# A change to a kernel

A Trainium2 kernel in Tile for eight cores. Each change is traced through the code before it is run; then its result is given, and at the end why.

## The inputs

From the reference program:

~~~python
D_MODEL = 1024
BATCH = 1
SEQ = 2048
DEPTH = 1
MIX_WIDTH = D_MODEL
WIDTH_A = MIX_WIDTH // 2
WIDTH_B = MIX_WIDTH - WIDTH_A
HEADS_A = 4
HEAD_DIM_A = WIDTH_A // HEADS_A
GROUPS_B = 4
CHUNK = 128
CONV_K = 3
PLE_DIM = 256
EPS = 1e-6
SPLITS = [WIDTH_A, WIDTH_A, WIDTH_A, WIDTH_B, WIDTH_B, WIDTH_B, WIDTH_B]
PROJ_WIDTH = sum(SPLITS)
kernel_name = "hybrid_sgu_shortconv_ple_trunk"
_drawn_inputs = setup_float32
def setup_float32(seed: int = 0) -> dict:
    key = jax.random.key(0)
    ks = jax.random.split(key, 16)
    f32 = jnp.float32
    x = jax.random.normal(ks[0], (BATCH, SEQ, D_MODEL), f32)
    p = jax.random.normal(ks[1], (DEPTH, BATCH, SEQ, PLE_DIM), f32)
    norm_g = 1.0 + 0.02 * jax.random.normal(ks[2], (DEPTH, D_MODEL), f32)
    w_in = jax.random.normal(ks[3], (DEPTH, D_MODEL, PROJ_WIDTH), f32) * D_MODEL ** -0.5
    ln_v_g = 1.0 + 0.02 * jax.random.normal(ks[4], (DEPTH, WIDTH_A), f32)
    ln_v_b = 0.02 * jax.random.normal(ks[5], (DEPTH, WIDTH_A), f32)
    w_s = 0.5 * jax.random.normal(ks[6], (DEPTH, HEADS_A, CHUNK, CHUNK), f32) * CHUNK ** -0.5
    b_s = 1.0 + 0.1 * jax.random.normal(ks[7], (DEPTH, HEADS_A, CHUNK), f32)
    conv_w = jax.random.normal(ks[8], (DEPTH, WIDTH_B, CONV_K), f32) * CONV_K ** -0.5
    w_out = jax.random.normal(ks[9], (DEPTH, MIX_WIDTH, D_MODEL), f32) * MIX_WIDTH ** -0.5
    ple_norm_g = 1.0 + 0.02 * jax.random.normal(ks[10], (DEPTH, D_MODEL), f32)
    w_ple_gate = jax.random.normal(ks[11], (DEPTH, D_MODEL, D_MODEL), f32) * D_MODEL ** -0.5
    w_ple_proj = 0.5 * jax.random.normal(ks[12], (DEPTH, PLE_DIM, D_MODEL), f32) * PLE_DIM ** -0.5
    final_g = 1.0 + 0.02 * jax.random.normal(ks[13], (D_MODEL,), f32)
    return {"x": x, "p": p, "norm_g": norm_g, "w_in": w_in, "ln_v_g": ln_v_g,
            "ln_v_b": ln_v_b, "w_s": w_s, "b_s": b_s, "conv_w": conv_w,
            "w_out": w_out, "ple_norm_g": ple_norm_g, "w_ple_gate": w_ple_gate,
            "w_ple_proj": w_ple_proj, "final_g": final_g}
def setup_float32(seed=0):
    import zlib
    import numpy as np
    out = dict(_drawn_inputs(seed))
    spreads = {}
    factors = {'norm_g': 3.172,
     'ln_v_g': 64.0,
     'ln_v_b': 64.0,
     'ple_norm_g': 64.0,
     'final_g': 7.519,
     'p': 7.726,
     'b_s': 5.361,
     'w_ple_gate': 8.0,
     'w_ple_proj': 7.731}
    for name, (base, spread) in spreads.items():
        noise = np.random.default_rng([zlib.crc32(name.encode()), seed]).standard_normal(out[name].shape)
        drawn = base * np.exp(spread * noise) if base else spread * noise
        out[name] = __import__('jax').numpy.asarray(drawn.astype(out[name].dtype))
    for name, factor in factors.items():
        out[name] = (out[name] * factor).astype(out[name].dtype)
    return out
def setup_inputs():
    return {k: jnp.asarray(v).astype(jnp.bfloat16) for k, v in setup_float32(0).items()}
~~~

## The kernel

This version passes the check below.

~~~python
import concourse.bass as bass
from concourse import mybir
from concourse.masks import make_identity
from concourse.libnrt import PhysicalAddress, logical_to_physical_core_id, get_dma_mask_from_physical
BF = mybir.dt.bfloat16
F32 = mybir.dt.float32
F32R = mybir.dt.float32r
ALU = mybir.AluOpType
ACT = mybir.ActivationFunctionType
EPS = 1e-6
ENG = mybir.EngineType
POOL = [ENG.Pool]
STEPS = [(0, 2), (64, 2), (128, 2), (192, 4), (224, 4)]
PARTS = [2, 4, 4, 2, 4]
ORDER = """
    ca0 um0 um1 cb0 cc0 p0 x10 ca1 pc0 sq0 t0 ca2 xt0 cb1 r20 cb2 rt20 pw20 cc1 da0 x11 sq1 t1 db0 xt1 cc2
    sg0 da1 x12 gp0 sq2 r21 t2 x20 db1 rt21 xt2 q30 pw21 xf0 r30 p1 sg1 rt30 pw30 r22 da2 pc1 rt22 mi0 pw22
    gp1 sd0 db2 x21 xf1 q31 p2 sg2 r31 ca3 pc2 rt31 pw31 cb3 gp2 cc3 mi1 ca4 x22 sd1 cb4 x13 q32 xf2 t3 p3
    sq3 xt3 r32 cc4 pc3 rt32 r23 da3 pw32 x14 rt23 db3 sq4 pw23 mi2 t4 sd2 r24 sg3 p4 xt4 rt24 pc4 gp3 da4
    pw24 x23 db4 xf3 q33 r33 sg4 rt33 pw33 gp4 x24 mi3 q34 xf4 sd3 r34 rt34 pw34 mi4 sd4
""".split()
def input_shard_spec():
    rows = ("core_a", "core_b", "hbm")
    return {"x": (None, rows, None), "p": (None, None, rows, None)}
def kernel(tc, ins, outs):
    nc = tc.nc
    with (
        tc.sbuf_pool(name="const", bufs=1) as cp,
        tc.sbuf_pool(name="work", bufs=2) as wp,
        tc.psum_pool(name="ps", bufs=6) as pp,
        tc.psum_pool(name="pt", bufs=2) as pt,
    ):
        Kernel(tc, ins, outs, cp, wp, pp, pt).run()
def eight(mask):
    bits = [b for b in range(16) if mask >> b & 1]
    return sum(1 << b for b in bits[:8])
class Kernel:
    def __init__(self, tc, ins, outs, cp, wp, pp, pt):
        self.tc, self.nc, self.ins, self.out = tc, tc.nc, ins, outs[0]
        self.cp, self.wp, self.pp, self.pt = cp, wp, pp, pt
    def run(self):
        nc, tc, cp = self.nc, self.tc, self.cp
        self.warm = cp.tile([128, 512], BF, name="warm")
        nc.vector.memset(self.warm[:], 0.0)
        self.ident = cp.tile([128, 128], BF, name="ident")
        make_identity(nc, self.ident[:])
        self.nhalf = cp.tile([128, 1], F32, name="nhalf")
        nc.gpsimd.memset(self.nhalf[:], -0.5)
        self.halo = cp.tile([128, 8, 2], BF, name="halo")
        nc.gpsimd.memset(self.halo[:], 0.0)
        self.rcs = [cp.tile([128, 8, 1024 // g], BF, name=f"rc{s}") for s, (_, g) in enumerate(STEPS)]
        with tc.manual_schedule(engines={ENG.Activation, ENG.SP}):
            self.loads()
        with tc.collective(
            replica_groups=[list(range(8))], shared_outs=[self.halo[:], *[t[:] for t in self.rcs]],
            sems=2 + sum(PARTS),
        ) as cc:
            self.cc = cc
            with tc.manual_schedule(engines={ENG.PE, ENG.Activation, ENG.DVE, ENG.Pool}):
                self.norm_and_v()
                self.send_halo()
                self.value_norm()
                self.branch_b()
                self.branch_a()
            with tc.manual_schedule(engines={ENG.PE, ENG.Activation, ENG.DVE, ENG.Pool, ENG.SP}):
                self.tail()
            self.store_all()
    def loads(self):
        nc, cp, ins = self.nc, self.cp, self.ins
        x = ins["x"]
        sp = nc.sync
        def tile(name, shape, dt=BF):
            t = cp.tile(shape, dt, name=name)
            setattr(self, name, t)
            return t
        self.xs = [cp.tile([128, 1024], BF, name=f"xs{n}") for n in range(2)]
        cst = tile("cst", [128, 128])
        nc.scalar.dma_start(out=cst[0:8, :], in_=ins["norm_g"][0].rearrange("(k p) -> k p", p=128))
        nc.scalar.preload_act_table_set("sigmoid_and_others")
        for n in range(2):
            sp.dma_start(out=self.xs[n][:], in_=x[0, 128 * n : 128 * n + 128, :])
        w_ap = ins["w_in"][0].rearrange("(k p) n -> p k n", p=128)
        w_v = tile("w_v", [128, 8, 512])
        for q in range(4):
            sp.dma_start(out=w_v[:, 2 * q : 2 * q + 2, :], in_=w_ap[:, 2 * q : 2 * q + 2, 512:1024])
        self.w_cols = {}
        def load_w(nm, off, q):
            t = cp.tile([128, 8, 256], BF, name=f"w_{nm}{q}")
            self.w_cols[nm, q] = t
            sp.dma_start(out=t[:], in_=w_ap[:, :, off + 256 * q : off + 256 * q + 256])
        load_w("gb", 2048, 0)
        load_w("zb", 3072, 0)
        load_w("gb", 2048, 1)
        load_w("zb", 3072, 1)
        ws_sb = tile("ws_sb", [128, 4, 128])
        sp.dma_start(out=ws_sb[:], in_=ins["w_s"][0].rearrange("h t s -> t h s"))
        bs_bc = tile("bs_bc", [128, 512])
        sp.dma_start(out=bs_bc[:], in_=ins["b_s"].rearrange("o h t -> o (h t)").broadcast_to([128, 512]))
        cst2 = tile("cst2", [128, 128])
        cwr = tile("cwr", [128, 384])
        sp.dma_start(out=cst2[0:8, :], in_=ins["ple_norm_g"][0].rearrange("(k p) -> k p", p=128))
        sp.dma_start(out=cst2[8:12, :], in_=ins["ln_v_g"][0].rearrange("(k p) -> k p", p=128))
        sp.dma_start(out=cst2[12:16, :], in_=ins["ln_v_b"][0].rearrange("(k p) -> k p", p=128))
        sp.dma_start(out=cwr[0:4, :], in_=ins["conv_w"][0].rearrange("(c p) k -> c (p k)", p=128))
        p_sb = tile("p_sb", [128, 2, 256])
        for two in ((("gc", 2560), ("h", 1536)), (("za", 1024), ("u", 0))):
            for q in range(2):
                for nm, off in two:
                    load_w(nm, off, q)
            if two[0][0] == "gc":
                sp.dma_start(out=p_sb[:], in_=ins["p"][0, 0].rearrange("(n p) k -> p n k", p=128))
        w_pp = tile("w_pp", [128, 2, 1024])
        sp.dma_start(out=w_pp[:], in_=ins["w_ple_proj"][0].rearrange("(k p) n -> p k n", p=128))
        w_o = tile("w_o", [128, 8, 1024])
        wo_ap = ins["w_out"][0].rearrange("(k p) n -> p k n", p=128)
        for q in (2, 3, 0, 1):
            sp.dma_start(out=w_o[:, 2 * q : 2 * q + 2, :], in_=wo_ap[:, 2 * q : 2 * q + 2, :])
        self.xr = {}
        self.load_xr(2)
        w_g = tile("w_g", [128, 8, 1024])
        wg_ap = ins["w_ple_gate"][0].rearrange("(k p) n -> p k n", p=128)
        for q in range(4):
            sp.dma_start(out=w_g[:, 2 * q : 2 * q + 2, :], in_=wg_ap[:, 2 * q : 2 * q + 2, :])
        self.load_xr(4)
        self.fgs = {}
        for G in (2, 4):
            R, F = 128 // G, 1024 // G
            self.fgs[G] = cp.tile([128, F], BF, name=f"fg{G}")
            for g in range(G):
                sp.dma_start(
                    out=self.fgs[G][R * g : R * g + R, :],
                    in_=ins["final_g"][None, F * g : F * g + F].broadcast_to([R, F]),
                )
    def load_xr(self, G):
        rows = [r for r, g in STEPS if g == G]
        R, F, lo, hi = 128 // G, 1024 // G, min(rows), max(rows) + 128 // G
        t = self.cp.tile([128, len(rows), F], BF, name=f"xr{G}")
        for g in range(G):
            self.nc.sync.dma_start(
                out=t[R * g : R * g + R, :, :],
                in_=self.ins["x"][0, lo:hi, F * g : F * g + F].rearrange("(s r) f -> r s f", r=R),
            )
        for i, r in enumerate(rows):
            self.xr[r] = t[:, i, :]
    def rsqrt_of(self, ss, scale, out_t):
        t = self.wp.tile([128, 1], F32, name="rs_t", bufs=4)
        self.nc.vector.tensor_scalar(out=t[:], in0=ss, scalar1=scale, scalar2=EPS, op0=ALU.mult, op1=ALU.add)
        self.nc.gpsimd.tensor_tensor(out=out_t[:], in0=t[:], in1=self.nhalf[:], op=ALU.pow)
    def norm_and_v(self):
        nc, cp, wp, pp, pt, ident = self.nc, self.cp, self.wp, self.pp, self.pt, self.ident
        ident32 = cp.tile([128, 128], F32, name="ident32")
        nc.gpsimd.tensor_copy(out=ident32[:], in_=ident[:])
        self.ones = cp.tile([128, 128], BF, name="ones")
        nc.gpsimd.memset(self.ones[:], 1.0)
        ones32 = cp.tile([128, 128], F32R, name="ones32")
        nc.vector.tensor_copy(out=ones32[:], in_=self.ones[:])
        junk = self.junk = cp.tile([128, 1024], BF, name="junk")
        xg = cp.tile([128, 8, 256], BF, name="xg")
        xT = self.xT = cp.tile([128, 8, 258], BF, name="xT")
        g1 = cp.tile([128, 8], F32, name="g1")
        psw = pp.tile([128, 512], F32, name="ps")
        for k in range(5):
            nc.tensor.matmul(psw[:], self.warm[:, 0:128], self.warm[:], start=True, stop=True)
        pg = pt.tile([128, 128], BF, name="tp")
        nc.tensor.transpose(pg[:, 0:8], self.cst[0:8, :], ident[0:8, 0:8])
        nc.vector.tensor_copy(out=g1[:], in_=pg[:, 0:8])
        rs1 = [cp.tile([128, 1], F32, name=f"rs1_{n}") for n in range(2)]
        tps = {}
        def transposes(n, hh):
            pool, nm = (pp, "ps") if n == 0 else (pt, "tp")
            tp = tps[n, hh] = pool.tile([128, 4, 128], BF, name=nm)
            for k in range(4):
                kk = 4 * hh + k
                nc.tensor.transpose(tp[:, k, :], self.xs[n][:, kk * 128 : (kk + 1) * 128], ident[:])
        def square(n):
            ss = wp.tile([128, 1], F32, name="ss")
            nc.scalar.activation(out=junk[:], in_=self.xs[n][:], func=ACT.Square, accum_out=ss[:])
            return ss
        def evac(n, hh):
            nc.vector.tensor_tensor(
                out=xg[:, 4 * hh : 4 * hh + 4, 128 * n : 128 * n + 128], in0=tps[n, hh][:],
                in1=g1[:, 4 * hh : 4 * hh + 4].unsqueeze(2).broadcast_to([128, 4, 128]), op=ALU.mult,
            )
        def diag(n):
            dg = wp.tile([128, 128], F32R, name="dg")
            nc.scalar.activation(out=dg[:], in_=ident32[:], func=ACT.Copy, scale=rs1[n][:])
            return dg
        def scale_mm(dg):
            ps = pp.tile([128, 128], F32, name="ps")
            nc.tensor.matmul(ps[:], ones32[:], dg[:], start=True, stop=True)
            return ps
        def scale_rows(n, ps):
            for hh in range(2):
                eng = nc.vector
                if (n, hh) == (0, 1):
                    eng = nc.gpsimd
                    by = wp.tile([128, 128], F32, name="rsbc")
                    nc.scalar.copy(out=by[:], in_=ps[:])
                    ps = by
                eng.tensor_tensor(
                    out=xT[:, 4 * hh : 4 * hh + 4, 2 + 128 * n : 130 + 128 * n],
                    in0=xg[:, 4 * hh : 4 * hh + 4, 128 * n : 128 * n + 128],
                    in1=ps[:].unsqueeze(1).broadcast_to([128, 4, 128]), op=ALU.mult,
                )
        psv = [pp.tile([128, 512], F32, name="ps") for _ in range(2)]
        def v_mm(n, ks):
            for k in ks:
                nc.tensor.matmul(
                    psv[n][:], xg[:, k, 128 * n : 128 * n + 128], self.w_v[:, k, :], start=(k == 0), stop=(k == 7)
                )
        ss0 = square(0)
        ss1 = square(1)
        transposes(0, 0)
        evac(0, 0)
        transposes(0, 1)
        self.rsqrt_of(ss0[:], 1.0 / 1024, rs1[0])
        evac(0, 1)
        transposes(1, 0)
        evac(1, 0)
        transposes(1, 1)
        self.rsqrt_of(ss1[:], 1.0 / 1024, rs1[1])
        evac(1, 1)
        dg0 = diag(0)
        dg1 = diag(1)
        v_mm(0, range(4))
        psr0 = scale_mm(dg0)
        scale_rows(0, psr0)
        v_mm(1, range(4))
        psr1 = scale_mm(dg1)
        scale_rows(1, psr1)
        v_mm(0, range(4, 8))
        v_mm(1, range(4, 8))
        self.psv, self.rs1 = psv, rs1
    def send_halo(self):
        nc, tc, cc, halo = self.nc, self.tc, self.cc, self.halo
        hs = self.cp.tile([128, 8, 2], BF, name="hs")
        nc.gpsimd.tensor_copy(out=hs[:], in_=self.xT[:, :, 256:258])
        for arm in tc.SwitchCoreId(POOL, n=128):
            r = arm.logical % 8
            base = arm.logical - r
            if r < 7:
                dst = logical_to_physical_core_id(base + r + 1)
                pa = PhysicalAddress.from_phys(dst, node_id=0)
                cc.remote_dma(
                    halo[:], hs[:], remote_sem=cc.sems[0], pid=pa.pnc, routing_id=pa.rid,
                    dma_engine_mask=eight(get_dma_mask_from_physical(int(arm), dst)),
                )
            else:
                cc.wait_entry_barrier(synchronizes=[halo[:]])
            if r > 0:
                m = get_dma_mask_from_physical(logical_to_physical_core_id(base + r - 1), int(arm))
                cc.wait_inc(cc.sems[0], bin(eight(m)).count("1"), acquire=[halo[:]])
    def proj(self, nm, c, hal=False):
        ps = self.pp.tile([128, 258], F32, name="ps")
        o = 0 if hal else 2
        w = 258 - o
        wt = self.w_cols[nm, c // 2]
        for k in range(8):
            self.nc.tensor.matmul(
                ps[:, 0:w], wt[:, k, 128 * (c % 2) : 128 * (c % 2) + 128], self.xT[:, k, o:258],
                start=(k == 0), stop=(k == 7),
            )
        return ps
    def silu_of(self, ps):
        nc, wp = self.nc, self.wp
        sg = wp.tile([128, 256], F32, name="sg")
        nc.scalar.activation(out=sg[:], in_=ps[:, 0:256], func=ACT.Sigmoid)
        zs = wp.tile([128, 256], F32, name="zs", bufs=3)
        nc.vector.tensor_tensor(out=zs[:], in0=ps[:, 0:256], in1=sg[:], op=ALU.mult)
        return zs
    def value_norm(self):
        nc, cp, wp, pp, pt, ident = self.nc, self.cp, self.wp, self.pp, self.pt, self.ident
        self.mixT = cp.tile([128, 8, 256], BF, name="mixT")
        vh, mv, sc = {}, {}, {}
        self.vh = vh
        def v_stats():
            st = [wp.tile([128, 6], F32, name="st") for _ in range(2)]
            va = [wp.tile([128, 1], F32, name="va") for _ in range(2)]
            for n in range(2):
                nc.vector.bn_stats(out=st[n][:], in_=self.psv[n][:])
            for n in range(2):
                mv[n] = wp.tile([128, 2], F32, name="mv")
                nc.vector.bn_aggr(out=mv[n][:], in_=st[n][:])
            for n in range(2):
                rs = self.rs1[n][:]
                nc.vector.tensor_scalar(
                    out=va[n][:], in0=mv[n][:, 1:2], scalar1=rs, scalar2=rs, op0=ALU.mult, op1=ALU.mult
                )
            for n in range(2):
                sc[n] = wp.tile([128, 1], F32, name="rsv")
                self.rsqrt_of(va[n][:], 1.0, sc[n])
        def v_hat(n):
            s = wp.tile([128, 1], F32, name="sc")
            nc.vector.tensor_tensor(out=s[:], in0=sc[n][:], in1=self.rs1[n][:], op=ALU.mult)
            vh[n] = cp.tile([128, 512], BF, name=f"vh{n}")
            nc.vector.tensor_scalar(
                out=vh[n][:], in0=self.psv[n][:], scalar1=mv[n][:, 0:1], scalar2=s[:], op0=ALU.subtract, op1=ALU.mult
            )
        v_stats()
        self.pairs = {}
        for G in (2, 4):
            t = self.pairs[G] = cp.tile([128, 128], F32, name=f"pair{G}")
            nc.gpsimd.memset(t[:], 0.0)
            for g in range(1 - G, G):
                nc.gpsimd.affine_select(
                    out=t[:], in_=t[:], compare_op=ALU.not_equal, fill=1.0 / 1024, base=128 // G * g,
                    pattern=[[-1, 128]], channel_multiplier=1,
                )
        v_hat(0)
        v_hat(1)
    def small_consts(self):
        nc, cp, pt, ident = self.nc, self.cp, self.pt, self.ident
        gl = cp.tile([128, 16], F32, name="gl")
        self.cw = cp.tile([128, 3, 4], F32, name="cw")
        tp = pt.tile([128, 8, 128], BF, name="tp")
        nc.tensor.transpose(tp[:, 0, 0:16], self.cst2[0:16, :], ident[0:16, 0:16])
        for k in range(3):
            nc.tensor.transpose(
                tp[:, 1 + k, 0:4], self.cwr[0:4, :].rearrange("c (p k) -> c k p", k=3)[:, k, :], ident[0:4, 0:4]
            )
        nc.scalar.copy(out=gl[:], in_=tp[:, 0, 0:16])
        nc.scalar.copy(out=self.cw[:], in_=tp[:, 1:4, 0:4])
        self.g2, self.lng, self.lnb = gl[:, 0:8], gl[:, 8:12], gl[:, 12:16]
    def spatial_consts(self):
        nc, cp, pp, pt, ident = self.nc, self.cp, self.pp, self.pt, self.ident
        wsT = self.wsT = cp.tile([128, 4, 128], BF, name="wsT")
        Bm = self.Bm = cp.tile([128, 4, 128], F32, name="Bm")
        for h in range(4):
            nc.gpsimd.affine_select(
                out=self.ws_sb[:, h, :], in_=self.ws_sb[:, h, :], compare_op=ALU.is_ge, fill=0.0, base=0,
                pattern=[[-1, 128]], channel_multiplier=1,
            )
        tp = pt.tile([128, 8, 128], BF, name="tp")
        for h in range(4):
            nc.tensor.transpose(tp[:, h, :], self.ws_sb[:, h, :], ident[:])
        nc.scalar.copy(out=wsT[:], in_=tp[:, 0:4, :])
        def bias():
            ps = pp.tile([128, 4, 128], F32, name="ps")
            nc.tensor.matmul(ps[:], self.ones[:], wsT[:], start=True, stop=True)
            for h in range(4):
                nc.vector.scalar_tensor_tensor(
                    out=Bm[:, h, :], in0=ps[:, h, :], scalar=self.lnb[:, h : h + 1],
                    in1=self.bs_bc[:, 128 * h : 128 * h + 128], op0=ALU.mult, op1=ALU.add,
                )
        return bias
    def branch_a(self):
        nc, wp, pp = self.nc, self.wp, self.pp
        zm = {}
        def z_of(c):
            return self.silu_of(self.proj("za", c))
        def mix(c, zs):
            ps = pp.tile([128, 2, 128], F32, name="ps")
            for n in range(2):
                nc.tensor.matmul(
                    ps[:, n, :], self.vh[n][:, 128 * c : 128 * c + 128], self.wsT[:, c, :], start=True, stop=True
                )
            mx = wp.tile([128, 2, 128], F32, name="mx")
            nc.vector.scalar_tensor_tensor(
                out=mx[:], in0=ps[:], scalar=self.lng[:, c : c + 1],
                in1=self.Bm[:, c, :].unsqueeze(1).broadcast_to([128, 2, 128]), op0=ALU.mult, op1=ALU.add,
            )
            zm[c] = wp.tile([128, 256], F32, name="zm", bufs=2)
            nc.vector.tensor_tensor(
                out=zm[c][:], in0=zs[:], in1=mx[:].rearrange("p a b -> p (a b)"), op=ALU.mult
            )
        def u_of(c):
            ps = self.proj("u", c)
            nc.vector.tensor_tensor(out=self.mixT[:, c, :], in0=ps[:, 0:256], in1=zm[c][:], op=ALU.mult)
        for c in (0, 2):
            zs = [z_of(c), z_of(c + 1)]
            mix(c, zs[0])
            mix(c + 1, zs[1])
            u_of(c)
            if c == 0:
                u_of(1)
        self.last_u = (self.proj("u", 3), zm[3])
    def branch_b(self):
        nc, cp, wp, pt = self.nc, self.cp, self.wp, self.pt
        xT = self.xT
        def gate(c, ps_gb):
            zs = self.silu_of(self.proj("zb", c))
            gz = wp.tile([128, 256], F32, name="gz", bufs=4)
            nc.vector.tensor_tensor(out=gz[:], in0=ps_gb[:, 0:256], in1=zs[:], op=ALU.mult)
            return gz
        def conv(c, gz):
            ps_gc = self.proj("gc", c, True)
            gcs = wp.tile([128, 258], F32, name="gcs")
            nc.scalar.copy(out=gcs[:], in_=ps_gc[:])
            ps_h = self.proj("h", c, True)
            xc = wp.tile([128, 258], F32, name="xc")
            nc.vector.tensor_tensor(out=xc[:], in0=ps_h[:], in1=gcs[:], op=ALU.mult)
            y0 = wp.tile([128, 256], F32, name="y0")
            nc.scalar.activation(out=y0[:], in_=xc[:, 0:256], func=ACT.Copy, scale=self.cw[:, 0, c : c + 1])
            y1 = wp.tile([128, 256], F32, name="y1")
            nc.vector.scalar_tensor_tensor(
                out=y1[:], in0=xc[:, 1:257], scalar=self.cw[:, 1, c : c + 1], in1=y0[:], op0=ALU.mult, op1=ALU.add
            )
            y2 = wp.tile([128, 256], F32, name="y2")
            nc.vector.scalar_tensor_tensor(
                out=y2[:], in0=xc[:, 2:258], scalar=self.cw[:, 2, c : c + 1], in1=y1[:], op0=ALU.mult, op1=ALU.add
            )
            nc.vector.tensor_tensor(out=self.mixT[:, 4 + c, :], in0=y2[:], in1=gz[:], op=ALU.mult)
        gz = []
        for c in (0, 2):
            ps_gb = [self.proj("gb", c), self.proj("gb", c + 1)]
            gz += [gate(c, ps_gb[0]), gate(c + 1, ps_gb[1])]
        self.small_consts()
        nc.gpsimd.tensor_copy(out=xT[:, :, 0:2], in_=self.halo[:])
        for c in range(4):
            conv(c, gz[c])
            if c == 0:
                bias = self.spatial_consts()
            if c == 1:
                bias()
            if c == 2:
                pT = self.pT = cp.tile([128, 2, 256], BF, name="pT")
                tp = pt.tile([128, 8, 128], BF, name="tp")
                for n in range(2):
                    for k in range(2):
                        nc.tensor.transpose(
                            tp[:, 2 * k + n, :], self.p_sb[:, n, 128 * k : 128 * k + 128], self.ident[:]
                        )
                nc.scalar.copy(out=pT[:], in_=tp[:, 0:4, :].rearrange("p (k n) r -> p k (n r)", n=2))
    def send(self, s, last):
        cc = self.cc
        rc, n = self.rcs[s], PARTS[s]
        sems = cc.sems[1 + sum(PARTS[:s]) : 1 + sum(PARTS[: s + 1])]
        w = 128 // n
        for arm in self.tc.SwitchCoreId(POOL, n=128):
            r = arm.logical % 8
            base = arm.logical - r
            for h in range(n):
                part = rc[w * h : w * h + w]
                if r == 0:
                    tot = 0
                    for q in range(1, 8):
                        m = get_dma_mask_from_physical(logical_to_physical_core_id(base + q), int(arm))
                        tot += bin(eight(m)).count("1")
                    cc.wait_inc(sems[h], tot, acquire=[part[:, 1:8, :]])
                else:
                    dst = logical_to_physical_core_id(base)
                    pa = PhysicalAddress.from_phys(dst, node_id=0)
                    cc.remote_dma(
                        part[:, r, :], part[:, 0, :], remote_sem=sems[h], pid=pa.pnc, routing_id=pa.rid,
                        dma_engine_mask=eight(get_dma_mask_from_physical(int(arm), dst)), local_sem=cc.sems[-1],
                    )
            if r > 0:
                cc.wait_inc(cc.sems[-1], 8 * n, acquire_for_writing=[rc[:, 0, :]], block_collective=last)
    def tail(self):
        nc, tc, cc = self.nc, self.tc, self.cc
        cp, wp, pp, pt, ident = self.cp, self.wp, self.pp, self.pt, self.ident
        steps = []
        for s, (r0, G) in enumerate(STEPS):
            d = dict(s=s, r0=r0, G=G, R=128 // G, F=1024 // G, K=8 // G)
            d["x"] = self.xr[r0]
            steps.append(d)
        def groups(d, lhs, rhs, ps, ks, last, first=0):
            R, F = d["R"], d["F"]
            for k in ks:
                for g in range(d["G"]):
                    nc.tensor.matmul(
                        ps[R * g : R * g + R, :], lhs(k), rhs[:, k, F * g : F * g + F], start=(k == first), stop=(k == last),
                    )
        def tile(d, nm, shape, dt=BF, bufs=2):
            d[nm] = wp.tile(shape, dt, name=nm, bufs=bufs)
            return d[nm]
        class Ops:
            pass
        ops = Ops()
        ps_u, zm = self.last_u
        def um_(h):
            hs = slice(128 * h, 128 * h + 128)
            nc.vector.tensor_tensor(out=self.mixT[:, 3, hs], in0=ps_u[:, hs], in1=zm[:, hs], op=ALU.mult)
        def p_(d):
            ps = d["pps"] = pp.tile([128, d["F"]], F32, name="ps")
            groups(d, lambda k: self.pT[:, k, d["r0"] : d["r0"] + d["R"]], self.w_pp, ps, range(2), 1)
        def pc_(d):
            d["pp"] = cp.tile([128, d["F"]], BF, name=f"ppv{d['s']}")
            nc.scalar.copy(out=d["pp"][:], in_=d["pps"][:])
        def c_(d, ks):
            if 4 in ks:
                d["c"] = pp.tile([128, d["F"]], F32, name="ps")
            groups(d, lambda k: self.mixT[:, k, d["r0"] : d["r0"] + d["R"]], self.w_o, d["c"], ks, 3, 4)
        def x1_(d):
            nc.vector.tensor_tensor(
                out=tile(d, "x1", [128, d["F"]], bufs=4)[:], in0=d["c"][:], in1=d["x"], op=ALU.add
            )
        def sq_(d):
            nc.scalar.activation(
                out=self.junk[:, 0 : d["F"]], in_=d["x1"][:], func=ACT.Square,
                accum_out=tile(d, "sq", [128, 1], F32, 4)[:],
            )
        def t_(d):
            tp = d["tp"] = pt.tile([128, 8, 128], BF, name="tp")
            for j in range(d["K"]):
                for o in range(0, 128, d["R"]):
                    nc.tensor.transpose(
                        tp[o : o + d["R"], j, :], d["x1"][:, 128 * j + o : 128 * j + o + d["R"]], ident[:]
                    )
        def xt_(d):
            G, R, K = d["G"], d["R"], d["K"]
            nc.vector.tensor_tensor(
                out=tile(d, "xT", [128, K, G, R], bufs=3)[:], in0=d["tp"][:, 0:K, :].rearrange("p j (g r) -> p j g r", g=G),
                in1=self.g2.rearrange("p (g j) -> p j g", g=G).unsqueeze(3).broadcast_to([128, K, G, R]), op=ALU.mult,
            )
        def r_(d, i):
            ps = d[f"ps{i}"] = pp.tile([128, 1], F32, name="ps")
            sq = d["sq"] if i == 2 else d["sq3"]
            for o in range(0, 128, d["R"]):
                hs = slice(o, o + d["R"])
                nc.tensor.matmul(ps[hs, :], self.pairs[d["G"]][:, hs], sq[:], start=True, stop=True)
        def rt_(d, i):
            t = tile(d, f"rt{i}", [128, 1], F32, 4)
            nc.vector.tensor_scalar(out=t[:], in0=d[f"ps{i}"][:], scalar1=EPS, scalar2=None, op0=ALU.add)
        def pw_(d, i):
            nc.gpsimd.tensor_tensor(
                out=tile(d, f"rs{i}", [128, 1], F32, 4)[:], in0=d[f"rt{i}"][:], in1=self.nhalf[:], op=ALU.pow
            )
        def d_(d, ks):
            if 0 in ks:
                d["d"] = pp.tile([128, d["F"]], F32, name="ps")
            groups(d, lambda k: d["xT"][:, k % d["K"], k // d["K"], :], self.w_g, d["d"], ks, 7)
        def sg_(d):
            nc.scalar.activation(
                out=tile(d, "gt", [128, d["F"]])[:], in_=d["d"][:], func=ACT.Sigmoid, scale=d["rs2"][:]
            )
        def gp_(d):
            nc.vector.tensor_tensor(out=tile(d, "gp", [128, d["F"]])[:], in0=d["gt"][:], in1=d["pp"][:], op=ALU.mult)
        def x2_(d):
            nc.vector.tensor_tensor(out=tile(d, "x2", [128, d["F"]])[:], in0=d["gp"][:], in1=d["x1"][:], op=ALU.add)
        def q3_(d):
            nc.scalar.activation(
                out=self.junk[:, 0 : d["F"]], in_=d["x2"][:], func=ACT.Square,
                accum_out=tile(d, "sq3", [128, 1], F32, 4)[:],
            )
        def xf_(d):
            nc.vector.tensor_tensor(
                out=tile(d, "xf", [128, d["F"]])[:], in0=d["x2"][:], in1=self.fgs[d["G"]][:], op=ALU.mult
            )
        def mi_(d):
            s = d["s"]
            rc = self.rcs[s]
            nc.vector.tensor_scalar(out=rc[:, 0, :], in0=d["xf"][:], scalar1=d["rs3"][:], scalar2=None, op0=ALU.mult)
        stores = self.stores = []
        def sd_(d):
            self.send(d["s"], len(stores) == len(STEPS) - 1)
            stores.append(d)
        for nm in ORDER:
            nm, s = nm[:-1], int(nm[-1])
            d = steps[s]
            if nm == "um":
                um_(s)
            elif nm in ("ca", "cb", "cc"):
                c_(d, {"a": (4, 5, 6, 7), "b": (0, 1, 2), "c": (3,)}[nm[1]])
            elif nm in ("da", "db"):
                d_(d, {"a": range(4), "b": range(4, 8)}[nm[1]])
            elif nm[:-1] in ("r", "rt", "pw"):
                {"r": r_, "rt": rt_, "pw": pw_}[nm[:-1]](d, int(nm[-1]))
            else:
                {
                    "p": p_, "pc": pc_, "x1": x1_, "sq": sq_, "t": t_, "xt": xt_, "sg": sg_, "gp": gp_, "x2": x2_,
                    "q3": q3_, "xf": xf_, "mi": mi_, "sd": sd_,
                }[nm](d)
    def store_all(self):
        nc, tc, stores = self.nc, self.tc, self.stores
        pid = {nc.sync: nc.sync.partition_id(), nc.scalar: nc.scalar.partition_id()}
        last = []
        def put(q, out, in_):
            one = q.dma_start(out=out, in_=in_, cond=(pid[q] == 0), cond_hint=True).ins
            if last:
                tc.add_manual_dep(
                    one, last[-1].name,
                    mybir.DependencyInfo(mybir.DependencyClass.NoSync, mybir.DependencyReason.DATA), reason="store order",
                )
            last.append(one)
        def store(d, queues, own):
            G, R, r0 = d["G"], d["R"], d["r0"]
            rc = self.rcs[d["s"]]
            out_v = self.out[0].rearrange("(q w) (g f) -> g w q f", q=8, g=G)
            if own:
                put(queues[0], out_v[:, r0 : r0 + R, 0, :], rc[:, 0, :])
            w = min(R, 128 // PARTS[d["s"]])
            for i, o in enumerate(range(0, 128, w)):
                r = r0 + o % R
                put(queues[i % 2], out_v[o // R, r : r + w, own:8, :], rc[o : o + w, own:8, :])
        for i, d in enumerate(stores):
            store(d, [nc.sync, nc.sync if i < len(stores) - 2 else nc.scalar], i == 1)
~~~

## The check

Each version is built for the chip and then run in the instruction-level simulator with its race detector on. The run must end, and the outputs must be finite and agree with the reference within bounds. A version can fail by a data race, a semaphore race, a deadlock, NaN or inf, wrong values, a read of memory that it has not written, or a refusal by the build. The simulator fills memory that was never written with NaN and refuses most reads of bytes that still belong to an earlier tile. Tile gives a tile its slot at its first write; tiles of one tag take their slots in the order in which the code first writes them, while other ready work may be reordered; a deadlock over slots is found when the kernel is built.

## Change 1, to the kernel above

~~~diff
--- before.py
+++ after.py
@@ -299,13 +299,15 @@
         v_stats()
         self.pairs = {}
         for G in (2, 4):
-            t = self.pairs[G] = cp.tile([128, 128], F32, name=f"pair{G}")
+            t = cp.tile([128, 128], F32, name=f"pair32_{G}")
             nc.gpsimd.memset(t[:], 0.0)
             for g in range(1 - G, G):
                 nc.gpsimd.affine_select(
                     out=t[:], in_=t[:], compare_op=ALU.not_equal, fill=1.0 / 1024, base=128 // G * g,
                     pattern=[[-1, 128]], channel_multiplier=1,
                 )
+            self.pairs[G] = cp.tile([128, 128], F32R, name=f"pair{G}")
+            nc.scalar.copy(out=self.pairs[G][:], in_=t[:])
         v_hat(0)
         v_hat(1)
     def small_consts(self):
@@ -486,10 +488,11 @@
                 out=tile(d, "x1", [128, d["F"]], bufs=4)[:], in0=d["c"][:], in1=d["x"], op=ALU.add
             )
         def sq_(d):
-            nc.scalar.activation(
-                out=self.junk[:, 0 : d["F"]], in_=d["x1"][:], func=ACT.Square,
-                accum_out=tile(d, "sq", [128, 1], F32, 4)[:],
-            )
+            with nc.allow_low_precision(reason="summed in float32, rounded once for the PE"):
+                nc.scalar.activation(
+                    out=self.junk[:, 0 : d["F"]], in_=d["x1"][:], func=ACT.Square,
+                    accum_out=tile(d, "sq", [128, 1], F32R, 4)[:],
+                )
         def t_(d):
             tp = d["tp"] = pt.tile([128, 8, 128], BF, name="tp")
             for j in range(d["K"]):
@@ -529,10 +532,11 @@
         def x2_(d):
             nc.vector.tensor_tensor(out=tile(d, "x2", [128, d["F"]])[:], in0=d["gp"][:], in1=d["x1"][:], op=ALU.add)
         def q3_(d):
-            nc.scalar.activation(
-                out=self.junk[:, 0 : d["F"]], in_=d["x2"][:], func=ACT.Square,
-                accum_out=tile(d, "sq3", [128, 1], F32, 4)[:],
-            )
+            with nc.allow_low_precision(reason="summed in float32, rounded once for the PE"):
+                nc.scalar.activation(
+                    out=self.junk[:, 0 : d["F"]], in_=d["x2"][:], func=ACT.Square,
+                    accum_out=tile(d, "sq3", [128, 1], F32R, 4)[:],
+                )
         def xf_(d):
             nc.vector.tensor_tensor(
                 out=tile(d, "xf", [128, d["F"]])[:], in0=d["x2"][:], in1=self.fgs[d["G"]][:], op=ALU.mult
~~~

### Trace

1. The diff, hunk by hunk.
 - `value_norm`: the mask for each G is built in a new const tile `pair32_{G}`, [128, 128] F32. A new F32R tile `pair{G}` of the same shape is written by an added `nc.scalar.copy`. The growth is two 512-byte rows per partition.
 - `sq_`: the `accum_out` tile of tag `sq`, [128, 1], goes from F32 to F32R inside `nc.allow_low_precision`. It keeps 4 buffers.
 - `q3_`: the same for tag `sq3`.
 - No semaphore, PSUM tag or index is edited. The only consumer of all three, `r_`, is untouched.

2. Writers before readers for the pairs. For G = 2, `range(1 - G, G)` gives g = -1, 0, 1 with base -64, 0, 64. For G = 4, g runs from -3 to 3 with base -96 to 96. The memset writes all 128 columns first, each select fills one diagonal, and the copy then reads the whole tile `t`. `self.pairs[G]` is assigned before the copy writes `self.pairs[G][:]`. The two tiles have different names for each G, so the second trip does not take the first trip's slot. Every byte that `r_` reads was written under that name. This closes at `nc.scalar.copy(out=self.pairs[G][:], in_=t[:])`.

3. Does the added ScalarE copy close a wait cycle? Its queue neighbours are the `by` copy of `scale_rows` before it and the first `ACT.Sigmoid` of `silu_of` after it. It waits for Pool's selects, which follow the `rsqrt_of` pows and `send_halo` on Pool. Pool in `send_halo` waits for the neighbour's halo. That halo depends on the neighbour's `hs` copy of `xT`, whose inputs come from ScalarE instructions issued before the added copy: the squares and `diag`. No core's halo send stands behind its own added copy. ScalarE may start its sigmoids later, but nothing earlier on Pool needs those sigmoids. No cycle forms.

4. Values after rounding. The mask holds 0 and 1/1024, a power of two, so rounding costs nothing. `sq` is a sum of squares rounded once to float32r, and it feeds a mean followed by `ALU.pow` with -0.5. The same format already carries `rs1` through `diag` into `scale_mm`. A relative error of that size is small beside the bf16 `x1` and `x2`, so no wrong value arises from rounding.

5. Are the accumulator outputs accepted as F32R? `accum_out=tile(d, "sq", [128, 1], F32R, 4)[:]` asks for a reduction written in a reduced format. The builder has a check on low-precision accumulation, and both writes stand inside `with nc.allow_low_precision(...)`. The tile is created and written inside the block. That check is answered for `sq` and `sq3`. The F32R copy into `pair{G}` has no accumulator.

6. Slots of `sq` and `sq3`. Each tag has five first writes over 4 buffers. In `ORDER`, `sq4` comes after `r20`, so the first slot's reader is already issued. `q34` comes after `r30`. The tags do not change, nor does the 4-byte element size. This closes.

7. The consumer, with its new operand types:
 `nc.tensor.matmul(ps[hs, :], self.pairs[d["G"]][:, hs], sq[:], start=True, stop=True)`
 with `for o in range(0, 128, d["R"])`.
 The stationary operand is now F32R [128, R], the moving operand is F32R [128, 1], and the output is R partitions of an F32 [128, 1] tile. The two operand types match each other.
 First use, `r20`: G = 2, R = 64. Trip o = 0 writes partitions 0-63 from 64 stationary columns. Trip o = 64 writes partitions 64-127, so its column tile starts at 64.
 Last use, `r34`: G = 4, R = 32. The trips start at 0, 32, 64 and 96, with 32 columns each.

8. Can a float32r matmul sit in a column tile? The one earlier F32R matmul is `nc.tensor.matmul(ps[:], ones32[:], dg[:], ...)`: 128 stationary columns, 128 moving columns, output from partition 0. It uses the whole array and says nothing about a tile at 64. The Trainium skill's PSUM page states that float32r matmuls force `col_grp=0xf`, the mask of all four 32-column groups. Its TensorE page states that the output's start partition fixes the column tile, and that a tile position which differs from it is refused. A 64-column matmul placed at partition 64 needs a mask for groups 2 and 3 only. The forced mask 0xf covers groups 0 to 3 and starts at group 0. The two demands cannot both hold for trip o = 64 of `r20`.

9. Could the trip with o = 0 pass alone? With M = 64 and the output at partition 0, the forced mask starts where the output starts, and the PSUM page reports such a mask with M = 70 on silicon, clearing the written quadrants only. So the first trip may be representable. The second trip is not, and it is always emitted, since every step has R of 64 or 32. In the old code the F32 operands carried no forced mask, so the same output slices were allowed there.

10. A second oddity of the same instruction is the moving operand `sq[:]`, which has one column. The only earlier float32r matmul moves 128 columns. The Trainium skill does not say whether a float32r matmul may move a single column, so this is left open and is not needed for the finding.

11. Remaining places. PSUM use in `r_` is still one bank per tile, and the o trips write disjoint quadrants with `start=True`, so neither clears bits that the other needs. `rt_` reads `d[f"ps{i}"]` as before. Sends and stores touch nothing that was edited. SBUF growth is about 1 KiB per partition; the large weights take roughly 92 KiB and `rcs` 32 KiB, far from the limit.

12. Weighing. Ordering, slots, precision and the accumulator check close. The fault that remains is static: in `r_`, F32R operands meet output slices starting at partitions 64, 32 and 96, while a float32r matmul takes all four column groups. It is met on every schedule when the instruction is made or checked, ahead of any run. The forecast is a refusal by the build at the column-tiled float32r matmul. The less likely alternative is that the builder takes the slice, in which case nothing else in the trace stands against a pass.

Verdict before the run: the build refuses it (chance of passing: 14 in 100).

### Result

The version was refused by the build.

~~~text
ValueError: Not enough space for pool "work" with 41.375 kb per partition, max_allocated=0 in MemoryType.SB. There was 41.25 kb per partition left
Pool allocated at kernel.py:37
~~~

## Trying a fix

The message says that pool "work" needs 41.375 kb per partition and that 41.25 kb was left, so 0.125 kb, or 128 bytes, is missing. Pool "const" is allocated first and holds one slot per name. Change 1 gives `value_norm` four masks where there were two: `pair2` and `pair4`, plus `pair32_2` and `pair32_4`. Each row is 128 × 4 = 512 bytes, so the change takes 1 kb; without it 42.25 kb would be left. Step 11 counted the growth but not the space left. The line at fault is `name=f"pair32_{G}"`: each scratch is dead once its copy has run. A repair must free at least 128 bytes. One name for both trips frees 512 and touches neither the F32R tiles nor the buffer counts of "work".

~~~diff
--- before.py
+++ after.py
@@ -300,5 +300,5 @@
         self.pairs = {}
         for G in (2, 4):
-            t = cp.tile([128, 128], F32, name=f"pair32_{G}")
+            t = cp.tile([128, 128], F32, name="pair32")
             nc.gpsimd.memset(t[:], 0.0)
             for g in range(1 - G, G):
~~~

Pool "work" then finds 41.75 kb for its 41.375. The second memset on Pool waits for the first ScalarE copy, which waits only for earlier Pool selects, so no cycle arises. The risk is a fault that the space error hid: `r_` gives float32r matmuls one moving column and outputs starting at partitions 32, 64 and 96. Steps 8 and 10 leave both as real dangers, and they weigh more than the space total. Chance of passing: 30 in 100.

The patched version was refused by the build.

~~~text
(Matmult: I-1038)Source Kernel "test_kernel:timed_kernel"File "kernel.py",line 514 [INTERNAL_ERROR] [NCC_IXCG864] ISA check failed - Please open a support ticket at https:/issues/new. You may also be able to obtain more information using the 'XLA_IR_DEBUG' and 'XLA_HLO_DEBUG' environment variables.
~~~

### A second try, on top of the first

The space fault is gone, and one that it hid shows. The message names a Matmult at line 514, the one in `r_`, and a failed ISA check; it does not say which rule. That instruction differs from the accepted float32r matmul of `scale_mm`, 128 by 128 from partition 0, in two ways. Its output starts at 64, or at 32, 64 and 96, while the Trainium skill's PSUM page says float32r forces `col_grp=0xf`. It also moves and writes one column, an odd count. Likely one or both fail. The F32R operands of change 1 set it off. A repair can bring the shape near `scale_mm`: one matmul over all 128 mask columns gives the same sums, and a second, zeroed column in `sq` and `sq3` makes the counts even.

~~~diff
--- before.py
+++ after.py
@@ -492,6 +492,7 @@
                 nc.scalar.activation(
                     out=self.junk[:, 0 : d["F"]], in_=d["x1"][:], func=ACT.Square,
-                    accum_out=tile(d, "sq", [128, 1], F32R, 4)[:],
-                )
+                    accum_out=tile(d, "sq", [128, 2], F32R, 4)[:, 0:1],
+                )
+                nc.scalar.copy(out=d["sq"][:, 1:2], in_=self.warm[:, 0:1])
         def t_(d):
             tp = d["tp"] = pt.tile([128, 8, 128], BF, name="tp")
@@ -508,12 +509,10 @@
             )
         def r_(d, i):
-            ps = d[f"ps{i}"] = pp.tile([128, 1], F32, name="ps")
+            ps = d[f"ps{i}"] = pp.tile([128, 2], F32, name="ps")
             sq = d["sq"] if i == 2 else d["sq3"]
-            for o in range(0, 128, d["R"]):
-                hs = slice(o, o + d["R"])
-                nc.tensor.matmul(ps[hs, :], self.pairs[d["G"]][:, hs], sq[:], start=True, stop=True)
+            nc.tensor.matmul(ps[:], self.pairs[d["G"]][:], sq[:], start=True, stop=True)
         def rt_(d, i):
             t = tile(d, f"rt{i}", [128, 1], F32, 4)
-            nc.vector.tensor_scalar(out=t[:], in0=d[f"ps{i}"][:], scalar1=EPS, scalar2=None, op0=ALU.add)
+            nc.vector.tensor_scalar(out=t[:], in0=d[f"ps{i}"][:, 0:1], scalar1=EPS, scalar2=None, op0=ALU.add)
         def pw_(d, i):
             nc.gpsimd.tensor_tensor(
@@ -536,6 +535,7 @@
                 nc.scalar.activation(
                     out=self.junk[:, 0 : d["F"]], in_=d["x2"][:], func=ACT.Square,
-                    accum_out=tile(d, "sq3", [128, 1], F32R, 4)[:],
-                )
+                    accum_out=tile(d, "sq3", [128, 2], F32R, 4)[:, 0:1],
+                )
+                nc.scalar.copy(out=d["sq3"][:, 1:2], in_=self.warm[:, 0:1])
         def xf_(d):
             nc.vector.tensor_tensor(
~~~

The matmul now starts at partition 0, takes 128 stationary columns and moves two written columns, so both suspected forms are gone. `rt_` reads only column 0, and the zero column cannot reach it. The 8 slots grow by at most 4 bytes each, so at most 32 bytes against 384 spare, and `ps` stays within one bank. The risks are a third ISA rule, such as one on the accumulator's F32R output, and rounding; neither weighs much. Chance of passing: 84 in 100.

The patched version passed the check.

The run confirms the freed space and that the float32r matmul builds in its new form; no run split its three changes, the full-width output, the full-width mask and the second column, so the rule was guessed. The patch cures both faults for the check, was not run on a chip, adds ten small ScalarE copies, and gives up overlap between the masks. The first forecast's "waits only for earlier Pool selects" is false: that copy also stands behind ScalarE's `by` copy. The second try's "in two ways" is one short: the refused matmul also takes 64 or 32 stationary columns where `scale_mm` takes 128.

## Why change 1 failed

Two rules decide the case. All SBUF pools that are open at the same time must fit in a partition together, which comes from the first message. Before the change, the masks were built directly in `pair{G}` and no scratch was needed. The accumulator tiles kept 4-byte elements, so "work" did not grow.

The second rule is on the float32r matmul's form, and the build's ISA check applies it. It refused the Matmult of `r_` with F32R operands, column slices of the mask as stationary operand, partition slices as output and one moving column. It accepted F32R operands with the whole mask, an output from partition 0 and two columns. Which of these differences it objects to is not shown; the Trainium skill's PSUM page, on the `col_grp` that float32r matmuls force, makes the output slices a candidate. Before the change, the same slices and the single column passed because the operands were F32.

On a chip. The build refuses this version, so no program exists and nothing reaches a chip.

The trace in hindsight. The outcome was right, but the first refusal came from a cause that the trace had cleared.

Step 11, "far from the limit", decided the miss. Its 92 and 32 KiB are right, but the other const tiles bring that pool to over 166 KiB, and "work" did not fit in the rest.

Steps 8, 9 and 12 pointed at the right instruction for the second refusal, but their column-tile reason was not tested apart from the one-column doubt of step 10. The patched version removes both.

Step 12, "The fault that remains", is false as a count of one: space failed first.

Step 3, "Pool in `send_halo` waits for the neighbour's halo", is false: `cc.wait_inc` there executes nothing and delays later accesses to `halo`. Its finding that no cycle forms holds.

The patched version settles step 5: it keeps both F32R accumulator outputs.

To carry over. When a change adds const tiles to a kernel whose weights stay resident, add up every tile of "const" and "work" in bytes, not just the large ones: here 1 KiB of scratch overran the partition by 128 bytes. When it also changes a matmul's operand type, compare the instruction's slices and column counts with a form that the build is known to accept.
